# A change to a kernel

A Trainium2 kernel in Tile. Each change is traced through the code before it is run; then its result is given, and at the end why.

## The inputs

From the reference program:

~~~python
D_MODEL = 2048
BATCH = 1
SEQ = 512
DEPTH = 1
DEC_BATCH = 1
DEC_SEQ = 32
PAST_LEN = 256
CHUNK = 64
HEAD_DIM = 64
D_SB = D_MODEL // 2
D_RWKV = D_MODEL - D_SB
H_SB = D_SB // HEAD_DIM
H_RWKV = D_RWKV // HEAD_DIM
DECAY_LORA = 64
AAA_LORA = 64
GATE_LORA = 128
RWKV_COLS = 3 * D_RWKV + DECAY_LORA + AAA_LORA + GATE_LORA
IN_COLS = 3 * D_SB + RWKV_COLS
D_FF = ((8 * D_MODEL // 3 + 255) // 256) * 256
FFN_CONV = 3
Q_BLOCK = 128
RMS_EPS = 1e-6
LNX_EPS = 1e-5 * HEAD_DIM
kernel_name = 'hymba_stickbreak_rwkv7_convffn_step'
_first_inputs = setup_inputs
_narrow_inputs = setup_inputs
~~~

The reference program's inputs, by name, type and shape:

~~~text
x_prompt: float32 [1, 512, 2048]
x_sample: float32 [1, 32, 2048]
cache_sb_k: float32 [1, 1, 16, 256, 64]
cache_sb_v: float32 [1, 1, 16, 256, 64]
state_rwkv: float32 [1, 1, 16, 64, 64]
state_rwkv_shift: float32 [1, 1, 1, 3328]
state_ffn_conv: float32 [1, 1, 2, 5632]
norm1_g: float32 [1, 2048]
w_in: float32 [1, 2048, 6400]
q_norm_g: float32 [1, 64]
k_norm_g: float32 [1, 64]
sb_out_g: float32 [1, 16, 64]
mu_shift: float32 [1, 3328]
w0: float32 [1, 1024]
w2: float32 [1, 64, 1024]
a0: float32 [1, 1024]
a2: float32 [1, 64, 1024]
g2: float32 [1, 128, 1024]
k_k: float32 [1, 1024]
k_a: float32 [1, 1024]
r_k: float32 [1, 16, 64]
lnx_w: float32 [1, 1024]
lnx_b: float32 [1, 1024]
w_out: float32 [1, 2048, 2048]
norm2_g: float32 [1, 2048]
w_ffn_up: float32 [1, 2048, 5632]
w_ffn_gate: float32 [1, 2048, 5632]
ffn_conv_w: float32 [1, 3, 5632]
ffn_conv_b: float32 [1, 5632]
w_ffn_down: float32 [1, 5632, 2048]
~~~

## The kernel

This version passes the check below. Parts that the changes do not touch are left out, as marked.

~~~python
from contextlib import ExitStack
import concourse.bass as bass
import concourse.tile as tile
from concourse import mybir
from concourse._compat import with_exitstack
from concourse.masks import make_identity
F32 = mybir.dt.float32
F32R = mybir.dt.float32r
BF16 = mybir.dt.bfloat16
AF = mybir.ActivationFunctionType
ALU = mybir.AluOpType
PSUM = bass.MemoryType.PSUM
DRAM = bass.MemoryType.DRAM
P = 128
DM = 2048
SEQ = 512
DEC = 32
PAST = 256
T = SEQ + DEC
HT = T // 2
KB = DM // P
DFF = 5632
NFF = DFF // P
NH = 16
NP = 8
HD = 64
C = 64
NC_ = 9
TW = NC_ * C
RMS_EPS = 1e-6
LNX_EPS = 1e-5 * HD
NEG = -1.0e30
KAPPA = 0.6065306597126334
LN2 = 0.6931471805599453
HALVES = [slice(0, HT), slice(HT, T)]
@with_exitstack
def hymba_step(ctx: ExitStack, tc: tile.TileContext, A: dict, O: dict):
# ... lines 38 to 40 left out
    V = nc.vector
    G = nc.gpsimd
    uid = [0]
    def nm(s):
        uid[0] += 1
        return f"{s}_{uid[0]}"
    cst = ctx.enter_context(tc.tile_pool(name="cst", bufs=1))
    xp = ctx.enter_context(tc.tile_pool(name="xp", bufs=KB))
    wp = ctx.enter_context(tc.tile_pool(name="wp", bufs=2))
    pj = ctx.enter_context(tc.tile_pool(name="pj", bufs=2, space=PSUM))
    sp_ = ctx.enter_context(tc.tile_pool(name="sps", bufs=4, space=PSUM))
    dr = ctx.enter_context(tc.tile_pool(name="dr", bufs=1, space=DRAM))
    def ps1(shape=(P, 512)):
        return sp_.tile(list(shape), F32, tag="ps", name=nm("ps"), padded_shape=[P, 512])
    def mm(tok, out, lhsT, rhs, start, stop):
        i = nc.tensor.matmul(out, lhsT, rhs, start=start, stop=stop, skip_group_check=True)
        tc.stamp_issue_order_token(i.ins, tok)
        return i
    def tr(tok, out, in_, ident):
        i = nc.tensor.transpose(out, in_, ident)
        tc.stamp_issue_order_token(i.ins, tok)
        return i
    SETS = {AF.Exp: "natural_log_exp_and_others", AF.Ln: "natural_log_exp_and_others",
            AF.Tanh: "sigmoid_and_others", AF.Sigmoid: "sigmoid_and_others", AF.Silu: "silu_and_others"}
    tab = {"set": None, "load": None, "since": []}
    def order(later, earlier):
        tc.add_manual_dep(later, earlier.name,
                          mybir.DependencyInfo(mybir.DependencyClass.NoSync, mybir.DependencyReason.SCHED_ONLY),
                          reason="table set")
    def fn(out, in_, func, **kw):
        need = SETS[func]
        if need != tab["set"]:
            ld = nc.scalar.preload_act_table_set(need).ins
            for e in tab["since"]:
                order(ld, e)
            if tab["load"] is not None:
                order(ld, tab["load"])
            tab.update(set=need, load=ld, since=[])
        i = act(out, in_, func, **kw).ins
        order(i, tab["load"])
        tab["since"].append(i)
    ident = cst.tile([P, P], F32, name="ident")
    make_identity(nc, ident)
    blk = cst.tile([P, P], F32, name="blk")
# ... lines 85 to 87 left out
    cen = cst.tile([P, P], F32, name="cen")
    V.scalar_tensor_tensor(cen, blk, -1.0 / HD, ident, op0=ALU.mult, op1=ALU.add)
    ones = cst.tile([P, P], F32, name="ones")
    G.memset(ones, 1.0)
    negtri = cst.tile([P, P], F32R, name="negtri")
    negone = cst.tile([P, P], F32R, name="negone")
    tmp = cst.tile([P, P], F32, name="tmpc")
    G.affine_select(out=tmp, in_=ones, pattern=[[-1, P]], compare_op=ALU.is_ge, fill=0.0, base=0, channel_multiplier=1)
    V.tensor_scalar(negtri, tmp, -1.0, None, op0=ALU.mult)
    V.tensor_scalar(negone, ones, -1.0, None, op0=ALU.mult)
    identb = cst.tile([P, P], BF16, name="identb")
    V.tensor_copy(identb, ident)
    maskb = cst.tile([P, P], BF16, name="maskb")
    V.tensor_scalar(maskb, tmp, NEG, None, op0=ALU.mult)
    cm = cst.tile([P, P], F32, name="cm")
# ... lines 103 to 105 left out
        G.affine_select(out=cm[r, 0:64], in_=cm[r, 0:64], pattern=[[1, 64]], compare_op=ALU.is_gt, fill=0.0,
                        base=0, channel_multiplier=-1)
        G.affine_select(out=cm[r, 64:128], in_=cm[r, 64:128], pattern=[[1, 64]], compare_op=ALU.is_ge, fill=0.0,
                        base=0, channel_multiplier=-1)
    mA = cst.tile([P, 64], F32, name="mA")
    mB = cst.tile([P, 64], F32, name="mB")
# ... lines 112 to 119 left out
        G.affine_select(out=v, in_=v, pattern=[[1, 32]], compare_op=ALU.is_ge, fill=0.0, base=-16, channel_multiplier=0)
        G.affine_select(out=v, in_=v, pattern=[[0, 32]], compare_op=ALU.is_ge, fill=0.0, base=15, channel_multiplier=-1)
    cbias = cst.tile([P, 4], F32, name="cbias")
# ... lines 123 to 126 left out
    m16 = cst.tile([P, 4], F32, name="m16")
# ... lines 128 to 130 left out
        G.affine_select(out=v, in_=v, pattern=[[-16, 4]], compare_op=ALU.is_ge, fill=0.0, base=0, channel_multiplier=1)
        G.affine_select(out=v, in_=v, pattern=[[16, 4]], compare_op=ALU.is_ge, fill=0.0, base=15, channel_multiplier=-1)
    par = {}
    def params(rows):
        n = sum(b.shape[0] for _, b in rows)
        nat = cst.tile([P, P], F32, tag="parn", name=nm("parn"))
        off = 0
        dst = cst.tile([P, n], F32, name=nm("par"))
        for name, b in rows:
            dma(nat[off:off + b.shape[0], :], b)
            par[name] = dst[:, off:off + b.shape[0]]
            off += b.shape[0]
        pt = ps1()
        tr(nm("t"), pt[:, :n], nat[:n, :], ident[:n, :n])
        V.tensor_copy(dst, pt[:, :n])
    def r128(ap):
        return ap.rearrange("(n p) -> n p", p=P)
    xh, xl = [], []
    with tc.tile_pool(name="x0", bufs=5) as x0:
        xs_t = []
        tiles = [(A["x_prompt"][0, P * i:P * i + P, :], P) for i in range(4)] + [(A["x_sample"][0], DEC)]
        raws = []
        for src, n in tiles:
            xr = x0.tile([P, DM], F32, tag="xr", name=nm("xr"))
# ... lines 155 to 161 left out
        for (src, n), xr in zip(tiles, raws):
            xs = x0.tile([P, DM], F32, tag="xs", name=nm("xs"))
            ss = x0.tile([P, 4], F32, tag="ss", name=nm("ss"))
            act(xs[:n], xr[:n], AF.Square, accum_out=ss[:n, 0:1])
            fn(ss[:n, 1:2], ss[:n, 0:1], AF.Ln, scale=1.0 / DM, bias=eps_b[:n])
            fn(ss[:n, 2:3], ss[:n, 1:2], AF.Exp, scale=-0.5)
            V.tensor_scalar(xs[:n], xr[:n], ss[:n, 2:3], None, op0=ALU.mult)
            xs_t.append((xs, n))
        for kb in range(KB):
            pt = ps1()
            pt2 = ps1()
            tk = nm("t")
            for i, (xs, n) in enumerate(xs_t):
                o = pt[:, P * i:P * i + P] if i < 4 else pt2[:, :n]
                tr(tk, o, xs[:n, kb * P:kb * P + P], ident[:n, :n])
            h = xp.tile([P, T], F32R, tag="xh", name=nm("xh"))
            l = xp.tile([P, T], F32R, tag="xl", name=nm("xl"))
# ... lines 179 to 191 left out
    nat = cst.tile([P, P], F32, tag="parn", name=nm("parn"))
# ... lines 193 to 197 left out
    qkg = cst.tile([P, 2], F32, name="qkg")
    V.tensor_scalar(qkg[:, 0:1], pt[:, 0:1], 0.125, None, op0=ALU.mult)
    V.tensor_copy(qkg[:, 1:2], pt[:, 1:2])
    oka = cst.tile([P, NP], F32, name="oka")
    V.tensor_scalar(oka, par["ka"], -1.0, 1.0, op0=ALU.mult, op1=ALU.add)
    def load_w(w, row0, n, c0):
        with tc.high_priority():
            raw = wp.tile([P, n, P], F32, tag="wr", name=nm("wr"), bufs=3, padded_shape=[P, 8, P])
            hi = wp.tile([P, n, P], F32R, tag="wh", name=nm("wh"), padded_shape=[P, 8, P])
            lo = wp.tile([P, n, P], F32R, tag="wl", name=nm("wl"), padded_shape=[P, 8, P])
            dma(raw, w[row0:row0 + n * P, c0:c0 + P].rearrange("(k p) n -> p k n", p=P))
            nc.scalar.copy(hi, raw)
            V.tensor_tensor(lo, raw, hi.bitcast(F32), op=ALU.subtract)
        return hi, lo
    def project(w, c0, row0, nk, rh, rl):
        ps = pj.tile([P, 2, 512], F32, tag="pj", name=nm("pj"))
        tok = nm("pj")
        k = 0
        while k < nk:
            n = min(8, nk - k)
            hi, lo = load_w(w, row0 + k * P, n, c0)
            for q in range(n):
                kk = k + q
                for t, s in enumerate(HALVES):
                    mm(tok, ps[:, t, :HT], hi[:, q, :], rh[kk][:, s], kk == 0, False)
                    mm(tok, ps[:, t, :HT], hi[:, q, :], rl[kk][:, s], False, False)
                for t, s in enumerate(HALVES):
                    mm(tok, ps[:, t, :HT], lo[:, q, :], rh[kk][:, s], False, kk == nk - 1)
            k += n
        return ps
    w_in = A["w_in"][0]
    side = tc.tile_pool(name="side", bufs=1)
    pool = side.__enter__()
    def tt(dtype=F32, w=TW):
        return pool.tile([P, w], dtype, tag="t", name=nm("t"), bufs=20, padded_shape=[P, TW])
    def sm(shape, tag, bufs=2, dtype=F32):
        return pool.tile(shape, dtype, tag=tag, name=nm(tag), bufs=bufs)
    shout = cst.tile([P, 2, 26], F32, name="shout")
    def shift_mix(ps, b, dst=None):
        x = tt()
        with tc.high_priority():
            G.memset(x[:, 0:1], 0.0)
            V.tensor_copy(x[:, SEQ + 1:SEQ + 2], par["sh"][:, b:b + 1])
            nc.scalar.copy(x[:, 1:1 + HT], ps[:, 0, :HT])
            nc.scalar.copy(x[:, 1 + HT:1 + SEQ], ps[:, 1, :SEQ - HT])
            V.tensor_copy(x[:, SEQ + 2:T + 2], ps[:, 1, SEQ - HT:HT])
        G.tensor_copy(shout[:, 0, b:b + 1], x[:, SEQ:SEQ + 1])
        G.tensor_copy(shout[:, 1, b:b + 1], x[:, T + 1:T + 2])
        d = tt()
        G.tensor_tensor(d[:, :T + 1], x[:, 0:T + 1], x[:, 1:T + 2], op=ALU.subtract)
        if dst is None:
            dst = tt()
        m = par["mu"][:, b:b + 1]
        V.scalar_tensor_tensor(dst[:, :SEQ], d[:, :SEQ], m, x[:, 1:1 + SEQ], op0=ALU.mult, op1=ALU.add)
        V.scalar_tensor_tensor(dst[:, SEQ:T], d[:, SEQ + 1:T + 1], m, x[:, SEQ + 2:T + 2], op0=ALU.mult, op1=ALU.add)
        return dst
    def headsum(src, lhsT=None, n=T):
        lhsT = blk if lhsT is None else lhsT
        out = []
        h0 = (n // 2) if n > 512 else n
        for a in range(0, n, h0):
            p = ps1()
            mm(nm("hs"), p[:, :h0], lhsT, src[:, a:a + h0], True, True)
            out.append((p, slice(a, a + h0), h0))
        return out
    dpad = pool.tile([P, 16, 32], F32, name="dpad")
    G.memset(dpad, 0.0)
    smask = pool.tile([P, NC_, C], F32, name="smask")
    G.memset(smask, 1.0)
    G.memset(smask[:, :, 0:1], 0.0)
    lin = pool.tile([P, T], F32, name="lin")
    gin = pool.tile([P, T], F32, name="gin")
    ps = project(w_in, 48 * P + 0, 0, KB, xh, xl)
# ... lines 271 to 273 left out
    ps = project(w_in, 49 * P, 0, KB, xh, xl)
    x = shift_mix(ps, 25)
    fn(gin, x[:, :T], AF.Sigmoid)
    ocat = dr.tile([16, P, T], F32, name="ocat", bufs=1)
    def sigmoid(ps_list, bias):
        e = tt()
        m = tt()
# ... lines 281 to 289 left out
        return out
    def c3(ap, w=C):
        return ap.rearrange("p (c t) -> p c t", t=w)
    CH = [(0, 5), (5, 9)]
    def rwkv_prep(p):
        S = {}
# ... lines 296 to 309 left out
        G.tensor_tensor(sig, cum, sig, op=ALU.subtract)
        eexc, einc, eneg = tt(), tt(), tt()
        fn(eexc, sig, AF.Exp, scale=-KAPPA)
        fn(einc, cum, AF.Exp, scale=-KAPPA)
        fn(eneg, cum, AF.Exp, scale=KAPPA)
        xr = shift_mix(project(w_in, (24 + p) * P, 0, KB, xh, xl), p)
        G.memset(xr[:, T:], 0.0)
        AR = sm([P, NC_, 2, C], "AR", 1)
# ... lines 318 to 320 left out
        sq = tt()
        act(sq, xk, AF.Square, scale=par["kk"][:, p:p + 1])
        rn = tt()
# ... lines 324 to 329 left out
        G.memset(kkn[:, T:], 0.0)
        V.scalar_tensor_tensor(AR[:, :, 0, :], c3(kkn), -1.0, c3(eexc), op0=ALU.mult, op1=ALU.mult)
        kp = tt()
        V.tensor_scalar(kp, a, par["ka"][:, p:p + 1], oka[:, p:p + 1], op0=ALU.mult, op1=ALU.add)
        G.tensor_tensor(kp, kp, xk, op=ALU.mult)
        G.tensor_tensor(a, a, kkn, op=ALU.mult)
        TIL = sm([P, NC_, 2, C], "TH")
        for h in range(2):
            r = slice(64 * h, 64 * h + 64)
            V.tensor_tensor(TIL[r, :, h, :], c3(a[r]), c3(eneg[r]), op=ALU.mult)
            V.tensor_tensor(TIL[r, :, 1 - h, :], c3(kp[r]), c3(eneg[r]), op=ALU.mult)
        HAT = sm([P, NC_, P], "TH")
        pc = sm([P, NC_, 1], "pc")
        G.tensor_copy(pc, c3(einc)[:, :, C - 1:C])
        V.tensor_tensor(HAT, TIL.rearrange("p c u t -> p c (u t)"), pc.to_broadcast([P, NC_, P]), op=ALU.mult)
        V.scalar_tensor_tensor(kp[:, :T], xr[:, :T], par["rk"][:, p:p + 1], kp[:, :T], op0=ALU.mult, op1=ALU.mult)
        vx = sm([P, C + TW], "vx", 1)
        xv = vx[:, C:]
        shift_mix(project(w_in, (40 + p) * P, 0, KB, xh, xl), 16 + p, dst=xv)
        G.memset(xv[:, T:], 0.0)
        G.memset(vx[:, 0:C], 0.0)
        bon = tt()
        for q, s, n in headsum(kp):
            V.tensor_tensor(bon[:, s], q[:, :n], xv[:, s], op=ALU.mult)
        S.update(AR=AR, TIL=TIL, HAT=HAT, vx=vx, bon=bon, pc=pc)
        return S
    def rwkv_amat(p, S):
        AR, TIL, HAT, vx = S["AR"], S["TIL"], S["HAT"], S["vx"]
        AM = [sm([P, NC_, P], f"AM{h}", 1) for h in range(2)]
        N = tt()
        N3 = c3(N)
        for h in range(2):
            r = slice(64 * h, 64 * h + 64)
            for c0 in range(0, NC_, 4):
                n = min(4, NC_ - c0)
                q = ps1()
                tk = nm("am")
                for c in range(n):
                    mm(tk, q[:, c * P:c * P + P], TIL[r, c0 + c].rearrange("p u t -> p (u t)"),
                       AR[r, c0 + c].rearrange("p u t -> p (u t)"), True, True)
                V.tensor_tensor(AM[h][:, c0:c0 + n, :], c3(q, P)[:, :n, :],
                                cm[:, None, :].to_broadcast([P, n, P]), op=ALU.mult)
            V.tensor_copy(N3[r], AM[h][r, :, 0:C])
            nc.scalar.copy(AM[h][r, :, 0:C], AR[r, :, 0, :])
        D3 = dpad.rearrange("p k c -> p c k")[:, 0:NC_, :]
        V.tensor_scalar(D3, N3[:, :, 0:16], m16[:, 0:1], None, op0=ALU.mult)
        for i in range(1, 4):
            V.scalar_tensor_tensor(D3, N3[:, :, 16 * i:16 * i + 16], m16[:, i:i + 1], D3, op0=ALU.mult, op1=ALU.add)
        E = tt(w=512).rearrange("p (a b c) -> p a b c", a=16, b=2)
        flat = lambda x: x.rearrange("p a b c -> p (a b c)")
        V.transpose(out=flat(E), in_=dpad.rearrange("p k c -> p (k c)"))
        X = tt(w=512).rearrange("p (a b c) -> p a b c", a=16, b=2)
        G.memset(X, 0.0)
        G.affine_select(out=X, in_=X, pattern=[[1, 16], [0, 2], [-1, 16]], compare_op=ALU.not_equal, fill=1.0, base=0,
                        channel_multiplier=0)
        t2 = tt(w=512).rearrange("p (a b c) -> p a b c", a=16, b=2)
        for j in range(15, 0, -1):
            w = 16 - j
            V.tensor_tensor(t2[:, 0:w, :, 0:j], E[:, j:j + 1, :, 0:j].to_broadcast([P, w, 2, j]),
                            X[:, j:16, :, j:j + 1].to_broadcast([P, w, 2, j]), op=ALU.mult)
            V.tensor_tensor(X[:, j:16, :, 0:j], X[:, j:16, :, 0:j], t2[:, 0:w, :, 0:j], op=ALU.add)
        XT = tt(w=512).rearrange("p (a b c) -> p a b c", a=16, b=2)
        G.tensor_copy(XT.rearrange("p r i k -> p k i r"), X)
        M, MT = tt(), tt()
        for src, dst in ((X, M), (XT, MT)):
            Z = tt(w=512).rearrange("p (k c) -> p k c", k=16)
            V.transpose(out=Z.rearrange("p k c -> p (k c)"), in_=flat(src))
            for i in range(4):
                G.tensor_scalar(c3(dst)[:, :, 16 * i:16 * i + 16], Z.rearrange("p k c -> p c k")[:, 0:NC_, :],
                                m16[:, i:i + 1], None, op0=ALU.mult)
        NA, NB = tt(), tt()
        G.tensor_tensor(c3(NA), N3, mA[:, None, :].to_broadcast([P, NC_, C]), op=ALU.mult)
        G.tensor_tensor(c3(NB), N3, mB[:, None, :].to_broadcast([P, NC_, C]), op=ALU.mult)
        def prod(L, R, fin):
            for a, b in CH:
                q = ps1()
                tk = nm("iv")
                for c in range(a, b):
                    for h in range(2):
                        r = slice(64 * h, 64 * h + 64)
                        mm(tk, q[r, (c - a) * C:(c - a + 1) * C], c3(L)[r, c, :], c3(R)[r, c, :], True, True)
                fin(q[:, :(b - a) * C], slice(a * C, b * C))
        GA = tt()
        prod(NA, MT, lambda q, s: nc.scalar.copy(GA[:, s], q))
        M2, M2T = tt(), tt()
        prod(GA, M, lambda q, s: V.tensor_tensor(M2[:, s], q, M[:, s], op=ALU.add))
        prod(M, GA, lambda q, s: V.tensor_tensor(M2T[:, s], q, MT[:, s], op=ALU.add))
        GB = tt()
        prod(NB, M2T, lambda q, s: nc.scalar.copy(GB[:, s], q))
        MI = tt()
        prod(GB, M2, lambda q, s: V.tensor_tensor(MI[:, s], q, M2[:, s], op=ALU.add))
        BK = sm([P, NC_, P], "BK", 1)
        for c0 in range(0, NC_, 4):
            n = min(4, NC_ - c0)
            q = ps1()
            tk = nm("bk")
            for c in range(n):
                tr(tk, q[:, c * P:c * P + P], HAT[:, c0 + c, :], ident)
            nc.scalar.copy(BK[:, c0:c0 + n, :], c3(q, P)[:, :n, :])
        XV = [sm([P, NC_, 2, C], f"XV{h}", 1) for h in range(2)]
        for w0_ in range(0, 10, 4):
            n = min(4, 10 - w0_)
            q = ps1()
            tk = nm("vt")
            for w in range(n):
                ww = w0_ + w
                if ww < 9:
                    tr(tk, q[:, w * P:w * P + P], vx[:, ww * C:ww * C + 2 * C], ident)
                else:
                    tr(tk, q[0:64, w * P:w * P + P], vx[:, ww * C:ww * C + C], ident)
# ... lines 440 to 445 left out
            for u in range(2):
                V.tensor_copy(XV[1][0:64, a - 1:w0_ + n - 1, u, :], q3[0:64, a - w0_:n, 64:128])
        S.update(AM=AM, MI=MI, BK=BK, XV=XV)
    def rwkv_chain(p, S):
        AR, AM, MI, BK, XV, pc = S["AR"], S["AM"], S["MI"], S["BK"], S["XV"], S["pc"]
        R = [slice(0, 64), slice(64, 128)]
        q = ps1()
        st_in = sm([64, 2, HD], "stin")
        dma(st_in, A["state_rwkv"][0, 0, 2 * p:2 * p + 2].rearrange("h v k -> v h k"))
        tr(nm("st"), q[:, :64], st_in.rearrange("v h k -> v (h k)"), ident[0:64, 0:64])
        for h in range(2):
            G.memset(XV[h][R[h], 0, 0, :], 0.0)
            nc.scalar.copy(XV[h][R[h], 8, 0, :], q[R[h], :64])
        stout = sm([P, 2, C], "stout", 2)
        for c in range(NC_):
            q = ps1()
            tk = nm("ru")
            for h in range(2):
                mm(tk, q[R[h], 0:C], AM[h][:, c, 0:C], XV[h][:, c, 0, :], True, True)
            ru = sm([P, C], "ru")
            V.tensor_copy(ru, q[:, 0:C])
            q2 = ps1()
            tk = nm("uu")
            for h in range(2):
                mm(tk, q2[R[h], 0:C], c3(MI)[R[h], c, :], ru[R[h], :], True, True)
            nc.scalar.copy(XV[0][R[0], c, 1, :], q2[R[0], 0:C])
            V.tensor_copy(XV[1][R[1], c, 1, :], q2[R[1], 0:C])
            q3 = ps1()
            tk = nm("xx")
            for h in range(2):
                mm(tk, q3[R[h], 0:C], BK[:, c, 64 * h:64 * h + 64], XV[h][:, c, 1, :], True, True)
            for h in range(2):
                dst = XV[h][R[h], c + 1, 0, :] if c < 7 else stout[R[h], c - 7, :]
                V.scalar_tensor_tensor(dst, XV[h][R[h], c, 0, :], pc[R[h], c, :], q3[R[h], 0:C], op0=ALU.mult,
                                       op1=ALU.add)
        q = ps1()
        tk = nm("so")
        so = sm([64, 2, P], "so")
        for u in range(2):
            tr(tk, q[0:64, u * P:u * P + P], stout[:, u, :], ident)
        V.tensor_copy(so.rearrange("v u k -> v (u k)"), q[0:64, 0:2 * P])
        dma(O["rwkv_prompt"][0, 0, 2 * p:2 * p + 2].rearrange("h v k -> v h k"), so[:, 0, :].rearrange("v (h k) -> v h k", h=2))
        dma(O["rwkv_sample"][0, 0, 2 * p:2 * p + 2].rearrange("h v k -> v h k"), so[:, 1, :].rearrange("v (h k) -> v h k", h=2))
        y = tt()
        for a, b in CH:
            q = ps1()
            tk = nm("y")
            for c in range(a, b):
                for h in range(2):
                    o = q[R[h], (c - a) * C:(c - a + 1) * C]
                    mm(tk, o, XV[h][R[h], c, 0, :], AR[R[h], c, 1, :], True, False)
                    mm(tk, o, XV[h][:, c, 1, :], AM[h][:, c, C:2 * C], False, True)
            nc.scalar.copy(y[:, a * C:b * C], q[:, :(b - a) * C])
        sq, yc, rs = tt(), tt(), tt()
        for q, s, n in headsum(y, cen):
            act(sq[:, s], q[:, :n], AF.Square)
            V.tensor_copy(yc[:, s], q[:, :n])
        for q, s, n in headsum(sq):
            fn(rs[:, s], q[:, :n], AF.Ln, scale=1.0 / HD, bias=lnx_b_)
        fn(rs[:, :T], rs[:, :T], AF.Exp, scale=-0.5)
# ... lines 506 to 512 left out
    SIDE = 4000
    prev = None
    for p in range(NP):
        S = rwkv_prep(p)
# ... lines 517 to 521 left out
    with tc.high_priority(SIDE):
        rwkv_chain(*prev)
    cv = [sm([P, NH, HD], f"AM{b}", 1) for b in range(2)]
    zs = sm([P, 2, NH * DEC], "XV0", 1)
    vn = sm([DEC, NH, HD], "XV1", 1)
    zn = tt()
    for b in range(2):
        dma(cv[b], A["cache_sb_v"][0, 0, :, b * P:b * P + P, :].rearrange("h t d -> t h d"))
    def attn_prep(p):
        out = {}
        for j, b in (("q", 0), ("k", 8)):
            ps = project(w_in, (b + p) * P, 0, KB, xh, xl)
            x = tt()
            sq = tt()
            with tc.high_priority():
                for t, s in enumerate(HALVES):
                    nc.scalar.copy(x[:, s], ps[:, t, :HT])
                    act(sq[:, s], ps[:, t, :HT], AF.Square)
            rn = tt()
            for q, s, n in headsum(sq):
                fn(rn[:, s], q[:, :n], AF.Ln, scale=1.0 / HD, bias=eps_b)
            fn(rn[:, :T], rn[:, :T], AF.Exp, scale=-0.5)
            g = qkg[:, 0:1] if j == "q" else qkg[:, 1:2]
            V.scalar_tensor_tensor(x[:, :T], x[:, :T], g, rn[:, :T], op0=ALU.mult, op1=ALU.mult)
            out[j] = x
        ps = project(w_in, (16 + p) * P, 0, KB, xh, xl)
        v = tt()
        with tc.high_priority():
            for t, s in enumerate(HALVES):
                nc.scalar.copy(v[:, s], ps[:, t, :HT])
        for j, src in (("k", out["k"]), ("v", v)):
            tm = sm([P, 5, P], "TH")
            q = ps1()
            q2 = ps1()
            tk = nm("kt")
            for i in range(4):
# ... lines 558 to 570 left out
        ck = sm([P, 2, 2, HD], "ck")
# ... lines 572 to 574 left out
        tk = nm("ck")
# ... lines 576 to 590 left out
    def softplus_split(z, n, pr=P):
        e = tt(w=n)
        act(e[:pr], z, AF.Abs)
        fn(e[:pr], e[:pr], AF.Exp, scale=-1.0)
        fn(e[:pr], e[:pr], AF.Ln, bias=1.0)
        V.scalar_tensor_tensor(e[:pr], z, 0.0, e[:pr], op0=ALU.max, op1=ALU.add)
        h = tt(F32R, n)
        l = tt(F32R, n)
        G.tensor_copy(h[:pr], e[:pr])
        G.tensor_tensor(l[:pr], e[:pr], h[:pr].bitcast(F32), op=ALU.subtract)
        return h, l
    ZPOS = [(0, 0), (1, 0), (2, 0), (1, 384)]
    ZW = [512, 384, 256, 128]
    ZN = [512, 512, 256]
    def out_norm(o, n, g, dst):
        sq = tt(w=n)
        act(sq, o, AF.Square)
        rn = tt(w=n)
        for q, s, m in headsum(sq, n=n):
            fn(rn[:, s], q[:, :m], AF.Ln, scale=1.0 / HD, bias=eps_b)
        fn(rn, rn, AF.Exp, scale=-0.5)
        V.scalar_tensor_tensor(dst, o, g, rn, op0=ALU.mult, op1=ALU.mult)
    def attn_main(p, D):
        vt = D["vt"]
        ob = None
        atts = []
        for h in range(2):
            r = slice(64 * h, 64 * h + 64)
            zb = [ps1() for _ in range(3)]
            tks = [nm("z") for _ in range(3)]
            for b in range(4):
                k, o = ZPOS[b]
                mm(tks[k], zb[k][:, o:o + ZW[b]], D["k"][r, b * P:b * P + P], D["q"][r, b * P:SEQ], b < 3, False)
                mm(tks[k], zb[k][:, o:o + P], identb, maskb, False, False)
            sp = [softplus_split(zb[k][:, :ZN[k]], ZN[k]) for k in range(3)]
            at = []
            for b in range(4):
                k, o = ZPOS[b]
                for b2 in range(3, b - 1, -1):
                    k2, o2 = ZPOS[b2]
                    w = ZW[b2]
                    L = negtri if b2 == b else negone
                    d = zb[k][:, o + ZW[b] - w:o + ZW[b]]
                    for part in sp[k2]:
                        mm(tks[k], d, L, part[:, o2:o2 + w], False, False)
            for k in range(3):
                a = tt(w=ZN[k])
                fn(a, zb[k][:, :ZN[k]], AF.Exp)
                at.append(a)
            atts.append(at)
        ob = ps1()
        for h in range(2):
            r = slice(64 * h, 64 * h + 64)
            tk = nm("pv")
            for b in range(4):
                k, o = ZPOS[b]
                mm(tk, ob[r, b * P:SEQ], vt[:, b, 64 * h:64 * h + 64], atts[h][k][:, o:o + ZW[b]], b == 0, b == 3)
        oo = tt(w=SEQ)
        nc.scalar.copy(oo, ob)
        out_norm(oo, SEQ, par["so"][:, p:p + 1], oo)
        dma(ocat[p, :, 0:SEQ], oo)
    prev = None
    for p in range(NP):
        D = attn_prep(p)
# ... lines 655 to 659 left out
    W = NH * DEC
    zn3 = zn[0:DEC, :W].rearrange("j (h i) -> j h i", i=DEC)
    G.affine_select(out=zn3, in_=zn3, pattern=[[0, NH], [1, DEC]], compare_op=ALU.is_gt, fill=NEG, base=0,
                    channel_multiplier=-1)
    spl = [softplus_split(zs[:, b, :], W) for b in range(2)] + [softplus_split(zn[0:DEC, :W], W, DEC)]
    at = []
    for b in range(3):
        q = ps1()
        tk = nm("zz")
        first = True
        for b2 in range(2, b - 1, -1):
            L = negtri if b2 == b else negone
            kr = P if b2 < 2 else DEC
            for part in spl[b2]:
                mm(tk, q[:, :W], L[0:kr, :], part[0:kr, :W], first, False)
                first = False
        a = tt(w=W)
        if b < 2:
            V.tensor_tensor(a, q[:, :W], zs[:, b, :], op=ALU.add)
            fn(a, a, AF.Exp)
        else:
            V.tensor_tensor(a[0:DEC], q[0:DEC, :W], zn[0:DEC, :W], op=ALU.add)
            fn(a[0:DEC], a[0:DEC], AF.Exp)
# ... lines 683 to 686 left out
        tk = nm("pv")
# ... lines 688 to 694 left out
    sq = tt(w=NP * DEC)
    act(sq, os_, AF.Square)
    rn = tt(w=NP * DEC)
    for q, s, m in headsum(sq, n=NP * DEC):
        fn(rn, q[:, :m], AF.Ln, scale=1.0 / HD, bias=eps_b)
    fn(rn, rn, AF.Exp, scale=-0.5)
    V.tensor_tensor(os_, os_, rn, op=ALU.mult)
# ... lines 702 to 711 left out
    fp = ctx.enter_context(tc.tile_pool(name="ffn", bufs=1, reuse_waits="tile"))
    def ft(w=548, dtype=F32, tag="f", bufs=6):
        return fp.tile([P, w], dtype, tag=tag, name=nm(tag), bufs=bufs)
    oh, ol = [], []
    for kb in range(KB):
        raw = ft(T)
        dma(raw[:, :T], ocat[kb])
        h = xp.tile([P, T], F32R, tag="xh", name=nm("oh"))
        l = xp.tile([P, T], F32R, tag="xl", name=nm("ol"))
# ... lines 721 to 724 left out
    x1 = fp.tile([P, KB, T], F32, name="x1")
    sacc = fp.tile([P, T], F32, name="sacc")
    rs2 = fp.tile([P, T], F32, name="rs2")
    gh, gl = [], []
    for m in range(KB):
        ms = slice(m * P, m * P + P)
        xr = fp.tile([P, 5, P], F32, tag="xr2", name=nm("xr2"), bufs=2)
        dma(xr[:, 0:4, :], A["x_prompt"][0, :, ms].rearrange("(i t) f -> t i f", t=P))
        dma(xr[0:DEC, 4, :], A["x_sample"][0, :, ms])
        q, q2 = ps1(), ps1()
        tk = nm("xt")
# ... lines 736 to 740 left out
        ps = project(A["w_out"][0], m * P, 0, KB, oh, ol)
# ... lines 742 to 744 left out
        sq = ft(T)
# ... lines 746 to 750 left out
        h = xp.tile([P, T], F32R, tag="xh", name=nm("gh"))
        l = xp.tile([P, T], F32R, tag="xl", name=nm("gl"))
# ... lines 753 to 761 left out
    fn(rs2, rs2, AF.Exp, scale=-0.5)
    cvout = fp.tile([P, 2, 2, NFF], F32, name="cvout")
    SEG = [(0, 0, HT, 0), (1, 0, SEQ - HT, HT), (1, SEQ - HT, HT, SEQ)]
    def ffn_block(f):
# ... lines 766 to 790 left out
        h = fp.tile([P, T], F32R, tag="hh", name=nm("hh"), bufs=9)
        l = fp.tile([P, T], F32R, tag="hl", name=nm("hl"), bufs=9)
# ... lines 793 to 819 left out
    for u, name in enumerate(("conv_prompt", "conv_sample")):
        q = ps1()
        tr(nm("cv"), q[0:88, 0:P], cvout[:, u].rearrange("p w f -> p (w f)"), ident)
        co = fp.tile([88, P], F32, tag="co", name=nm("co"), bufs=2)
# ... lines 824 to 826 left out
_INS = ["x_prompt", "x_sample", "cache_sb_k", "cache_sb_v", "state_rwkv", "state_rwkv_shift", "state_ffn_conv",
# ... lines 828 to 830 left out
_OUTS = [("y_prompt", (1, 512, 2048)), ("y_sample", (1, 32, 2048)),
# ... lines 832 to 835 left out
def kernel(**inputs):
# ... lines 837 to 843 left out
    for name in _INS:
        a = _np.ascontiguousarray(inputs[name])
        arrays[f"in_{name}"] = a
        args[name] = nc.dram_tensor(f"in_{name}", a.shape, _mybir.dt.from_np(a.dtype), kind="ExternalInput").ap()
    for name, shape in _OUTS:
        outs[name] = nc.dram_tensor(f"out_{name}", shape, _mybir.dt.float32, kind="ExternalOutput").ap()
# ... lines 850 to 854 left out
~~~

## The check

Each version is built for the chip and then run in the instruction-level simulator with its race detector on. The run must end, and the outputs must be finite and agree with the reference within bounds. A version can fail by a data race, a semaphore race, a deadlock, NaN or inf, wrong values, a read of memory that it has not written, or a refusal by the build. The simulator fills memory that was never written with NaN and refuses most reads of bytes that still belong to an earlier tile. Tile gives a tile its slot at its first write; tiles of one tag take their slots in the order in which the code first writes them, while other ready work may be reordered; a deadlock over slots is found when the kernel is built.

## Change 1, to the kernel above

~~~diff
--- before.py
+++ after.py
@@ -48,10 +48,10 @@
     xp = ctx.enter_context(tc.tile_pool(name="xp", bufs=KB))
     wp = ctx.enter_context(tc.tile_pool(name="wp", bufs=2))
     pj = ctx.enter_context(tc.tile_pool(name="pj", bufs=2, space=PSUM))
-    sp_ = ctx.enter_context(tc.tile_pool(name="sps", bufs=4, space=PSUM))
+    sp_ = ctx.enter_context(tc.tile_pool(name="sps", bufs=2, space=PSUM))
     dr = ctx.enter_context(tc.tile_pool(name="dr", bufs=1, space=DRAM))
-    def ps1(shape=(P, 512)):
-        return sp_.tile(list(shape), F32, tag="ps", name=nm("ps"), padded_shape=[P, 512])
+    def ps1(tag="pa"):
+        return sp_.tile([P, 512], F32, tag=tag, name=nm(tag))
     def mm(tok, out, lhsT, rhs, start, stop):
         i = nc.tensor.matmul(out, lhsT, rhs, start=start, stop=stop, skip_group_check=True)
         tc.stamp_issue_order_token(i.ins, tok)
@@ -169,7 +169,7 @@
             xs_t.append((xs, n))
         for kb in range(KB):
             pt = ps1()
-            pt2 = ps1()
+            pt2 = ps1("pb")
             tk = nm("t")
             for i, (xs, n) in enumerate(xs_t):
                 o = pt[:, P * i:P * i + P] if i < 4 else pt2[:, :n]
@@ -200,11 +200,12 @@
     V.tensor_copy(qkg[:, 1:2], pt[:, 1:2])
     oka = cst.tile([P, NP], F32, name="oka")
     V.tensor_scalar(oka, par["ka"], -1.0, 1.0, op0=ALU.mult, op1=ALU.add)
+    WN = 4
     def load_w(w, row0, n, c0):
         with tc.high_priority():
-            raw = wp.tile([P, n, P], F32, tag="wr", name=nm("wr"), bufs=3, padded_shape=[P, 8, P])
-            hi = wp.tile([P, n, P], F32R, tag="wh", name=nm("wh"), padded_shape=[P, 8, P])
-            lo = wp.tile([P, n, P], F32R, tag="wl", name=nm("wl"), padded_shape=[P, 8, P])
+            raw = wp.tile([P, n, P], F32, tag="wr", name=nm("wr"), bufs=4, padded_shape=[P, WN, P])
+            hi = wp.tile([P, n, P], F32R, tag="wh", name=nm("wh"), bufs=3, padded_shape=[P, WN, P])
+            lo = wp.tile([P, n, P], F32R, tag="wl", name=nm("wl"), bufs=3, padded_shape=[P, WN, P])
             dma(raw, w[row0:row0 + n * P, c0:c0 + P].rearrange("(k p) n -> p k n", p=P))
             nc.scalar.copy(hi, raw)
             V.tensor_tensor(lo, raw, hi.bitcast(F32), op=ALU.subtract)
@@ -214,7 +215,7 @@
         tok = nm("pj")
         k = 0
         while k < nk:
-            n = min(8, nk - k)
+            n = min(WN, nk - k)
             hi, lo = load_w(w, row0 + k * P, n, c0)
             for q in range(n):
                 kk = k + q
@@ -228,28 +229,30 @@
     w_in = A["w_in"][0]
     side = tc.tile_pool(name="side", bufs=1)
     pool = side.__enter__()
-    def tt(dtype=F32, w=TW):
-        return pool.tile([P, w], dtype, tag="t", name=nm("t"), bufs=20, padded_shape=[P, TW])
+    BUFS = {"t": 10, "e": 2, "m": 6, "y": 4, "b": 4}
+    def tt(dtype=F32, w=TW, tag="t"):
+        return pool.tile([P, w], dtype, tag=tag, name=nm(tag), bufs=BUFS[tag], padded_shape=[P, TW])
     def sm(shape, tag, bufs=2, dtype=F32):
         return pool.tile(shape, dtype, tag=tag, name=nm(tag), bufs=bufs)
     shout = cst.tile([P, 2, 26], F32, name="shout")
+    om = cst.tile([P, 26], F32, name="om")
+    V.tensor_scalar(om, par["mu"], -1.0, 1.0, op0=ALU.mult, op1=ALU.add)
     def shift_mix(ps, b, dst=None):
-        x = tt()
+        x = tt(tag="e")
+        if dst is None:
+            dst = tt()
         with tc.high_priority():
             G.memset(x[:, 0:1], 0.0)
-            V.tensor_copy(x[:, SEQ + 1:SEQ + 2], par["sh"][:, b:b + 1])
-            nc.scalar.copy(x[:, 1:1 + HT], ps[:, 0, :HT])
-            nc.scalar.copy(x[:, 1 + HT:1 + SEQ], ps[:, 1, :SEQ - HT])
+            G.tensor_copy(x[:, SEQ + 1:SEQ + 2], par["sh"][:, b:b + 1])
+            V.tensor_copy(x[:, 1:1 + HT], ps[:, 0, :HT])
+            V.tensor_copy(x[:, 1 + HT:1 + SEQ], ps[:, 1, :SEQ - HT])
             V.tensor_copy(x[:, SEQ + 2:T + 2], ps[:, 1, SEQ - HT:HT])
+            act(dst[:, :T].rearrange("p (u t) -> p u t", u=2), ps[:, :, :HT], AF.Copy, scale=om[:, b:b + 1])
         G.tensor_copy(shout[:, 0, b:b + 1], x[:, SEQ:SEQ + 1])
         G.tensor_copy(shout[:, 1, b:b + 1], x[:, T + 1:T + 2])
-        d = tt()
-        G.tensor_tensor(d[:, :T + 1], x[:, 0:T + 1], x[:, 1:T + 2], op=ALU.subtract)
-        if dst is None:
-            dst = tt()
         m = par["mu"][:, b:b + 1]
-        V.scalar_tensor_tensor(dst[:, :SEQ], d[:, :SEQ], m, x[:, 1:1 + SEQ], op0=ALU.mult, op1=ALU.add)
-        V.scalar_tensor_tensor(dst[:, SEQ:T], d[:, SEQ + 1:T + 1], m, x[:, SEQ + 2:T + 2], op0=ALU.mult, op1=ALU.add)
+        V.scalar_tensor_tensor(dst[:, :SEQ], x[:, :SEQ], m, dst[:, :SEQ], op0=ALU.mult, op1=ALU.add)
+        V.scalar_tensor_tensor(dst[:, SEQ:T], x[:, SEQ + 1:T + 1], m, dst[:, SEQ:T], op0=ALU.mult, op1=ALU.add)
         return dst
     def headsum(src, lhsT=None, n=T):
         lhsT = blk if lhsT is None else lhsT
@@ -333,36 +336,34 @@
         V.tensor_scalar(kp, a, par["ka"][:, p:p + 1], oka[:, p:p + 1], op0=ALU.mult, op1=ALU.add)
         G.tensor_tensor(kp, kp, xk, op=ALU.mult)
         G.tensor_tensor(a, a, kkn, op=ALU.mult)
-        TIL = sm([P, NC_, 2, C], "TH")
+        TIL = sm([P, NC_, 2, C], "TH", 1)
         for h in range(2):
             r = slice(64 * h, 64 * h + 64)
             V.tensor_tensor(TIL[r, :, h, :], c3(a[r]), c3(eneg[r]), op=ALU.mult)
             V.tensor_tensor(TIL[r, :, 1 - h, :], c3(kp[r]), c3(eneg[r]), op=ALU.mult)
-        HAT = sm([P, NC_, P], "TH")
         pc = sm([P, NC_, 1], "pc")
         G.tensor_copy(pc, c3(einc)[:, :, C - 1:C])
-        V.tensor_tensor(HAT, TIL.rearrange("p c u t -> p c (u t)"), pc.to_broadcast([P, NC_, P]), op=ALU.mult)
         V.scalar_tensor_tensor(kp[:, :T], xr[:, :T], par["rk"][:, p:p + 1], kp[:, :T], op0=ALU.mult, op1=ALU.mult)
         vx = sm([P, C + TW], "vx", 1)
         xv = vx[:, C:]
         shift_mix(project(w_in, (40 + p) * P, 0, KB, xh, xl), 16 + p, dst=xv)
         G.memset(xv[:, T:], 0.0)
         G.memset(vx[:, 0:C], 0.0)
-        bon = tt()
+        bon = tt(tag="b")
         for q, s, n in headsum(kp):
             V.tensor_tensor(bon[:, s], q[:, :n], xv[:, s], op=ALU.mult)
-        S.update(AR=AR, TIL=TIL, HAT=HAT, vx=vx, bon=bon, pc=pc)
+        S.update(AR=AR, TIL=TIL, vx=vx, bon=bon, pc=pc)
         return S
     def rwkv_amat(p, S):
-        AR, TIL, HAT, vx = S["AR"], S["TIL"], S["HAT"], S["vx"]
+        AR, TIL, vx = S["AR"], S["TIL"], S["vx"]
         AM = [sm([P, NC_, P], f"AM{h}", 1) for h in range(2)]
-        N = tt()
+        N = tt(tag="m")
         N3 = c3(N)
         for h in range(2):
             r = slice(64 * h, 64 * h + 64)
             for c0 in range(0, NC_, 4):
                 n = min(4, NC_ - c0)
-                q = ps1()
+                q = ps1("pb")
                 tk = nm("am")
                 for c in range(n):
                     mm(tk, q[:, c * P:c * P + P], TIL[r, c0 + c].rearrange("p u t -> p (u t)"),
@@ -371,57 +372,59 @@
                                 cm[:, None, :].to_broadcast([P, n, P]), op=ALU.mult)
             V.tensor_copy(N3[r], AM[h][r, :, 0:C])
             nc.scalar.copy(AM[h][r, :, 0:C], AR[r, :, 0, :])
+        HAT = TIL.rearrange("p c u t -> p c (u t)")
+        V.tensor_tensor(HAT, HAT, S["pc"].to_broadcast([P, NC_, P]), op=ALU.mult)
         D3 = dpad.rearrange("p k c -> p c k")[:, 0:NC_, :]
         V.tensor_scalar(D3, N3[:, :, 0:16], m16[:, 0:1], None, op0=ALU.mult)
         for i in range(1, 4):
             V.scalar_tensor_tensor(D3, N3[:, :, 16 * i:16 * i + 16], m16[:, i:i + 1], D3, op0=ALU.mult, op1=ALU.add)
-        E = tt(w=512).rearrange("p (a b c) -> p a b c", a=16, b=2)
+        E = tt(w=512, tag="m").rearrange("p (a b c) -> p a b c", a=16, b=2)
         flat = lambda x: x.rearrange("p a b c -> p (a b c)")
         V.transpose(out=flat(E), in_=dpad.rearrange("p k c -> p (k c)"))
-        X = tt(w=512).rearrange("p (a b c) -> p a b c", a=16, b=2)
+        X = tt(w=512, tag="m").rearrange("p (a b c) -> p a b c", a=16, b=2)
         G.memset(X, 0.0)
         G.affine_select(out=X, in_=X, pattern=[[1, 16], [0, 2], [-1, 16]], compare_op=ALU.not_equal, fill=1.0, base=0,
                         channel_multiplier=0)
-        t2 = tt(w=512).rearrange("p (a b c) -> p a b c", a=16, b=2)
+        t2 = tt(w=512, tag="m").rearrange("p (a b c) -> p a b c", a=16, b=2)
         for j in range(15, 0, -1):
             w = 16 - j
             V.tensor_tensor(t2[:, 0:w, :, 0:j], E[:, j:j + 1, :, 0:j].to_broadcast([P, w, 2, j]),
                             X[:, j:16, :, j:j + 1].to_broadcast([P, w, 2, j]), op=ALU.mult)
             V.tensor_tensor(X[:, j:16, :, 0:j], X[:, j:16, :, 0:j], t2[:, 0:w, :, 0:j], op=ALU.add)
-        XT = tt(w=512).rearrange("p (a b c) -> p a b c", a=16, b=2)
+        XT = tt(w=512, tag="m").rearrange("p (a b c) -> p a b c", a=16, b=2)
         G.tensor_copy(XT.rearrange("p r i k -> p k i r"), X)
-        M, MT = tt(), tt()
+        M, MT = tt(tag="m"), tt(tag="m")
         for src, dst in ((X, M), (XT, MT)):
-            Z = tt(w=512).rearrange("p (k c) -> p k c", k=16)
+            Z = tt(w=512, tag="m").rearrange("p (k c) -> p k c", k=16)
             V.transpose(out=Z.rearrange("p k c -> p (k c)"), in_=flat(src))
             for i in range(4):
                 G.tensor_scalar(c3(dst)[:, :, 16 * i:16 * i + 16], Z.rearrange("p k c -> p c k")[:, 0:NC_, :],
                                 m16[:, i:i + 1], None, op0=ALU.mult)
-        NA, NB = tt(), tt()
+        NA, NB = tt(tag="m"), tt(tag="m")
         G.tensor_tensor(c3(NA), N3, mA[:, None, :].to_broadcast([P, NC_, C]), op=ALU.mult)
         G.tensor_tensor(c3(NB), N3, mB[:, None, :].to_broadcast([P, NC_, C]), op=ALU.mult)
         def prod(L, R, fin):
             for a, b in CH:
-                q = ps1()
+                q = ps1("pb")
                 tk = nm("iv")
                 for c in range(a, b):
                     for h in range(2):
                         r = slice(64 * h, 64 * h + 64)
                         mm(tk, q[r, (c - a) * C:(c - a + 1) * C], c3(L)[r, c, :], c3(R)[r, c, :], True, True)
                 fin(q[:, :(b - a) * C], slice(a * C, b * C))
-        GA = tt()
+        GA = tt(tag="m")
         prod(NA, MT, lambda q, s: nc.scalar.copy(GA[:, s], q))
-        M2, M2T = tt(), tt()
+        M2, M2T = tt(tag="m"), tt(tag="m")
         prod(GA, M, lambda q, s: V.tensor_tensor(M2[:, s], q, M[:, s], op=ALU.add))
         prod(M, GA, lambda q, s: V.tensor_tensor(M2T[:, s], q, MT[:, s], op=ALU.add))
-        GB = tt()
+        GB = tt(tag="m")
         prod(NB, M2T, lambda q, s: nc.scalar.copy(GB[:, s], q))
-        MI = tt()
+        MI = tt(tag="b")
         prod(GB, M2, lambda q, s: V.tensor_tensor(MI[:, s], q, M2[:, s], op=ALU.add))
         BK = sm([P, NC_, P], "BK", 1)
         for c0 in range(0, NC_, 4):
             n = min(4, NC_ - c0)
-            q = ps1()
+            q = ps1("pb")
             tk = nm("bk")
             for c in range(n):
                 tr(tk, q[:, c * P:c * P + P], HAT[:, c0 + c, :], ident)
@@ -429,7 +432,7 @@
         XV = [sm([P, NC_, 2, C], f"XV{h}", 1) for h in range(2)]
         for w0_ in range(0, 10, 4):
             n = min(4, 10 - w0_)
-            q = ps1()
+            q = ps1("pb")
             tk = nm("vt")
             for w in range(n):
                 ww = w0_ + w
@@ -449,7 +452,7 @@
     def rwkv_chain(p, S):
         AR, AM, MI, BK, XV, pc = S["AR"], S["AM"], S["MI"], S["BK"], S["XV"], S["pc"]
         R = [slice(0, 64), slice(64, 128)]
-        q = ps1()
+        q = ps1("pb")
         st_in = sm([64, 2, HD], "stin")
         dma(st_in, A["state_rwkv"][0, 0, 2 * p:2 * p + 2].rearrange("h v k -> v h k"))
         tr(nm("st"), q[:, :64], st_in.rearrange("v h k -> v (h k)"), ident[0:64, 0:64])
@@ -458,19 +461,19 @@
             nc.scalar.copy(XV[h][R[h], 8, 0, :], q[R[h], :64])
         stout = sm([P, 2, C], "stout", 2)
         for c in range(NC_):
-            q = ps1()
+            q = ps1("pb")
             tk = nm("ru")
             for h in range(2):
                 mm(tk, q[R[h], 0:C], AM[h][:, c, 0:C], XV[h][:, c, 0, :], True, True)
             ru = sm([P, C], "ru")
             V.tensor_copy(ru, q[:, 0:C])
-            q2 = ps1()
+            q2 = ps1("pb")
             tk = nm("uu")
             for h in range(2):
                 mm(tk, q2[R[h], 0:C], c3(MI)[R[h], c, :], ru[R[h], :], True, True)
             nc.scalar.copy(XV[0][R[0], c, 1, :], q2[R[0], 0:C])
             V.tensor_copy(XV[1][R[1], c, 1, :], q2[R[1], 0:C])
-            q3 = ps1()
+            q3 = ps1("pb")
             tk = nm("xx")
             for h in range(2):
                 mm(tk, q3[R[h], 0:C], BK[:, c, 64 * h:64 * h + 64], XV[h][:, c, 1, :], True, True)
@@ -478,7 +481,7 @@
                 dst = XV[h][R[h], c + 1, 0, :] if c < 7 else stout[R[h], c - 7, :]
                 V.scalar_tensor_tensor(dst, XV[h][R[h], c, 0, :], pc[R[h], c, :], q3[R[h], 0:C], op0=ALU.mult,
                                        op1=ALU.add)
-        q = ps1()
+        q = ps1("pb")
         tk = nm("so")
         so = sm([64, 2, P], "so")
         for u in range(2):
@@ -486,9 +489,9 @@
         V.tensor_copy(so.rearrange("v u k -> v (u k)"), q[0:64, 0:2 * P])
         dma(O["rwkv_prompt"][0, 0, 2 * p:2 * p + 2].rearrange("h v k -> v h k"), so[:, 0, :].rearrange("v (h k) -> v h k", h=2))
         dma(O["rwkv_sample"][0, 0, 2 * p:2 * p + 2].rearrange("h v k -> v h k"), so[:, 1, :].rearrange("v (h k) -> v h k", h=2))
-        y = tt()
+        y = tt(tag="y")
         for a, b in CH:
-            q = ps1()
+            q = ps1("pb")
             tk = nm("y")
             for c in range(a, b):
                 for h in range(2):
@@ -496,7 +499,7 @@
                     mm(tk, o, XV[h][R[h], c, 0, :], AR[R[h], c, 1, :], True, False)
                     mm(tk, o, XV[h][:, c, 1, :], AM[h][:, c, C:2 * C], False, True)
             nc.scalar.copy(y[:, a * C:b * C], q[:, :(b - a) * C])
-        sq, yc, rs = tt(), tt(), tt()
+        sq, yc, rs = tt(tag="y"), tt(tag="y"), tt(tag="y")
         for q, s, n in headsum(y, cen):
             act(sq[:, s], q[:, :n], AF.Square)
             V.tensor_copy(yc[:, s], q[:, :n])
@@ -524,14 +527,14 @@
     cv = [sm([P, NH, HD], f"AM{b}", 1) for b in range(2)]
     zs = sm([P, 2, NH * DEC], "XV0", 1)
     vn = sm([DEC, NH, HD], "XV1", 1)
-    zn = tt()
+    zn = tt(tag="b")
     for b in range(2):
         dma(cv[b], A["cache_sb_v"][0, 0, :, b * P:b * P + P, :].rearrange("h t d -> t h d"))
     def attn_prep(p):
         out = {}
         for j, b in (("q", 0), ("k", 8)):
             ps = project(w_in, (b + p) * P, 0, KB, xh, xl)
-            x = tt()
+            x = tt(tag="e")
             sq = tt()
             with tc.high_priority():
                 for t, s in enumerate(HALVES):
@@ -542,15 +545,16 @@
                 fn(rn[:, s], q[:, :n], AF.Ln, scale=1.0 / HD, bias=eps_b)
             fn(rn[:, :T], rn[:, :T], AF.Exp, scale=-0.5)
             g = qkg[:, 0:1] if j == "q" else qkg[:, 1:2]
-            V.scalar_tensor_tensor(x[:, :T], x[:, :T], g, rn[:, :T], op0=ALU.mult, op1=ALU.mult)
-            out[j] = x
+            y = tt()
+            V.scalar_tensor_tensor(y[:, :T], x[:, :T], g, rn[:, :T], op0=ALU.mult, op1=ALU.mult)
+            out[j] = y
         ps = project(w_in, (16 + p) * P, 0, KB, xh, xl)
-        v = tt()
+        v = tt(tag="e")
         with tc.high_priority():
             for t, s in enumerate(HALVES):
                 nc.scalar.copy(v[:, s], ps[:, t, :HT])
         for j, src in (("k", out["k"]), ("v", v)):
-            tm = sm([P, 5, P], "TH")
+            tm = sm([P, 5, P], "TH" if j == "k" else "AR", 1)
             q = ps1()
             q2 = ps1()
             tk = nm("kt")
@@ -594,14 +598,15 @@
         fn(e[:pr], e[:pr], AF.Exp, scale=-1.0)
         fn(e[:pr], e[:pr], AF.Ln, bias=1.0)
         V.scalar_tensor_tensor(e[:pr], z, 0.0, e[:pr], op0=ALU.max, op1=ALU.add)
-        h = tt(F32R, n)
-        l = tt(F32R, n)
+        h = tt(F32R, n, "m")
+        l = tt(F32R, n, "m")
         G.tensor_copy(h[:pr], e[:pr])
         G.tensor_tensor(l[:pr], e[:pr], h[:pr].bitcast(F32), op=ALU.subtract)
         return h, l
-    ZPOS = [(0, 0), (1, 0), (2, 0), (1, 384)]
+    GRP = [(3, 2), (1,), (0,)]
     ZW = [512, 384, 256, 128]
-    ZN = [512, 512, 256]
+    ZPOS = {3: (0, 0), 2: (0, 128), 1: (1, 0), 0: (2, 0)}
+    ZN = [384, 384, 512]
     def out_norm(o, n, g, dst):
         sq = tt(w=n)
         act(sq, o, AF.Square)
@@ -612,40 +617,33 @@
         V.scalar_tensor_tensor(dst, o, g, rn, op0=ALU.mult, op1=ALU.mult)
     def attn_main(p, D):
         vt = D["vt"]
-        ob = None
-        atts = []
-        for h in range(2):
-            r = slice(64 * h, 64 * h + 64)
-            zb = [ps1() for _ in range(3)]
-            tks = [nm("z") for _ in range(3)]
-            for b in range(4):
-                k, o = ZPOS[b]
-                mm(tks[k], zb[k][:, o:o + ZW[b]], D["k"][r, b * P:b * P + P], D["q"][r, b * P:SEQ], b < 3, False)
-                mm(tks[k], zb[k][:, o:o + P], identb, maskb, False, False)
-            sp = [softplus_split(zb[k][:, :ZN[k]], ZN[k]) for k in range(3)]
-            at = []
-            for b in range(4):
-                k, o = ZPOS[b]
-                for b2 in range(3, b - 1, -1):
-                    k2, o2 = ZPOS[b2]
-                    w = ZW[b2]
-                    L = negtri if b2 == b else negone
-                    d = zb[k][:, o + ZW[b] - w:o + ZW[b]]
-                    for part in sp[k2]:
-                        mm(tks[k], d, L, part[:, o2:o2 + w], False, False)
-            for k in range(3):
-                a = tt(w=ZN[k])
-                fn(a, zb[k][:, :ZN[k]], AF.Exp)
-                at.append(a)
-            atts.append(at)
         ob = ps1()
         for h in range(2):
             r = slice(64 * h, 64 * h + 64)
-            tk = nm("pv")
-            for b in range(4):
-                k, o = ZPOS[b]
-                mm(tk, ob[r, b * P:SEQ], vt[:, b, 64 * h:64 * h + 64], atts[h][k][:, o:o + ZW[b]], b == 0, b == 3)
-        oo = tt(w=SEQ)
+            sp = []
+            tkv = nm("pv")
+            for k, bs in enumerate(GRP):
+                zb = ps1("pb")
+                tk = nm("z")
+                for b in bs:
+                    o = ZPOS[b][1]
+                    mm(tk, zb[:, o:o + ZW[b]], D["k"][r, b * P:b * P + P], D["q"][r, b * P:SEQ], b == bs[0], False)
+                    mm(tk, zb[:, o:o + P], identb, maskb, False, False)
+                sp.append(softplus_split(zb[:, :ZN[k]], ZN[k]))
+                for b in bs:
+                    o = ZPOS[b][1]
+                    for b2 in range(3, b - 1, -1):
+                        k2, o2 = ZPOS[b2]
+                        w = ZW[b2]
+                        L = negtri if b2 == b else negone
+                        for part in sp[k2]:
+                            mm(tk, zb[:, o + ZW[b] - w:o + ZW[b]], L, part[:, o2:o2 + w], False, False)
+                a = tt(w=ZN[k], tag="y")
+                fn(a, zb[:, :ZN[k]], AF.Exp)
+                for b in bs:
+                    o = ZPOS[b][1]
+                    mm(tkv, ob[r, b * P:SEQ], vt[:, b, 64 * h:64 * h + 64], a[:, o:o + ZW[b]], b == 3, b == 0)
+        oo = tt(w=SEQ, tag="b")
         nc.scalar.copy(oo, ob)
         out_norm(oo, SEQ, par["so"][:, p:p + 1], oo)
         dma(ocat[p, :, 0:SEQ], oo)
@@ -673,7 +671,7 @@
             for part in spl[b2]:
                 mm(tk, q[:, :W], L[0:kr, :], part[0:kr, :W], first, False)
                 first = False
-        a = tt(w=W)
+        a = tt(w=W, tag="y")
         if b < 2:
             V.tensor_tensor(a, q[:, :W], zs[:, b, :], op=ALU.add)
             fn(a, a, AF.Exp)
~~~

### Trace

1. The diff, hunk by hunk.
 - `sp_` goes from 4 bufs of one tag to 2 bufs each of `pa` (default) and `pb`.
 - Start-up `pt2` moves to `pb`.
 - `load_w`/`project`: blocks of 4 instead of 8, bufs 4/3/3.
 - `tt` gets tags t10, e2, m6, y4, b4. `shift_mix` is rewritten with new `om`.
 - `rwkv_prep`: `TH` has 1 buf, `HAT` is gone, `bon` moves to `b`.
 - `rwkv_amat`: `HAT` is made in place over `TIL`; `m`, `b` and `pb` tags.
 - `rwkv_chain`: `pb` and `y` tags.
 - `attn_prep`: `x`, `v` in `e`, result in `t`; `tm` in `TH` (k) or `AR` (v), 1 buf each.
 - `softplus_split`: h, l in `m`. `attn_main`: three groups with `zb` in `pb`, `ob` in `pa` opened early. Decode `a` in `y`.

2. PSUM banks. `pj`: 2 bufs × [P,2,512] F32 = 4 banks. `pa` 2 + `pb` 2 = 4. Total 8 of 8, which fits.

3. Weights. nk=16, WN=4: k = 0, 4, 8, 12. Start is at kk=0 only. The last block has q=3, kk=15, stop on the lo product. Each block needs one slot of each weight tag, so it closes.

4. `shift_mix` values. dst = (1-mu)·x[t] from PSUM, plus mu·x[t-1]. `dst[:, :T]` splits as 2×272, matching `ps[:, :, :HT]`. Column 0 gets mu·0, column 511 gets x[511] (token 510), column 512 gets x[513] (the `sh` state), column 543 gets x[544]. These equal the old formula. `om` is [P,26], and mu has 3328/128 = 26 columns, written by `params` before use. ACT may read PSUM across banks in fp32. The only new GpSimd op works on SBUF, not PSUM. Values close.

5. `HAT` in place. All `am` matmuls read `TIL` before the `tensor_tensor` in code, so the overwrite is a tracked write after read. Later readers (`BK` transposes) want the scaled value. `TIL` is not read in `rwkv_chain`. No fault.

6. Do 6 `m` slots suffice in `rwkv_amat`? First writes: N, E, X, t2, XT, Z1 fill all 6. M takes E's slot, Z2 takes t2's, MT takes X's. Then N, M, MT, NA, NB are live (5), and N goes. GA: M, MT, NA, NB, GA. M2, M2T: M, MT, NB, GA, M2, M2T = 6. GB follows once M, MT or GA is free. It closes exactly.

7. `b` and `y`: bon(p-1), MI(p-1), bon(p), MI(p) = 4. The printed chain uses y, sq, yc, rs = 4. Lines 506-512 are left out. `AR` with one buf: AR(p) waits for chain(p-1), whose printed tiles use `pb`, `y`, the two-slot `stin`, `stout`, `ru` and `so`, and `pa` for headsum. The printed producers of AR(p) are SBUF tiles, so the wait holds no `pa` bank. The printed `t` tiles held (a, eexc, einc, eneg, xr, xk, kkn, kp) are 8 of 10. No cycle is visible here.

8. Space. `side`: t-type tiles grow from 20 to 26 × 2304 = +13824; `TH` -4608; `wp` 28672 → 20480 = -8192; `om` +128 (104 padded to 32s). Net +1152 bytes. The total cannot be formed because tiles are left out; growth is small.

9. `attn_main` arithmetic. Group 0: b=3 at 0:128 starts the bank, b=2 at 128:384 starts without the flag. The Trainium skill's PSUM page says the first matmul with the flag clears the bits of the whole bank × quadrants, so b=2 overwrites. Then b=2,b2=3 targets 256:384 and b2=2 targets 128:384, both right. `ob`: b=3 starts 384:512; b=2 overwrites 256:384 and adds to 384:512; b=0 ends. Heads use rows 0:64 and 64:128, different quadrants. Values close. Six `m` tiles per head match 6 slots.

10. Now `tm`. Is a one-buffer `AR` slot enough for v? `attn_main` reads `vt = D["vt"]` as `vt[:, b, 64 * h:64 * h + 64]` for b 0..3, which fits `tm` [P,5,P] for j == "v". The line storing it in D is among the left-out ones, but no other tile printed in `attn_prep` has this form. `prev = None` followed by `D = attn_prep(p)` at the head of the loop shows the one-stage delay: main(p-1) comes after prep(p). Lines 655-659 are left out.

11. Trip p=0: vt(0) takes the `AR` slot once chain(7) has finished with AR. It stays live until main(0)'s last pv matmul.
 Trip p=1, prep(1): k uses `TH`. Then for v, `tm` wants `AR`, which still holds vt(0). Before that, `q = ps1()` and `q2 = ps1()` take the two `pa` banks: blocks 0..3 fill 512 columns of q, and the 32-row sample block goes to q2. Those banks are released only after their copies into vt(1). The copy lines are left out, but the transposes have to be evacuated into `tm`.

12. Can main(0) free vt(0) first? Its pv matmuls write `ob = ps1()`, tag `pa`. First writes within a tag follow code order, so ob(0) comes after q and q2 of prep(1), and after any `pa` of the `ck` part. High priority does not alter that. Both `pa` banks are held, so ob(0) gets none.
 The ring is: vt(1) waits for release of vt(0); vt(0) waits for pv matmuls into ob(0); ob(0) waits for a `pa` bank; the banks wait for copies into vt(1). It closes.

13. Did the earlier version have this ring? `TH` had 2 bufs for both k and v: vt(0) held one, and k(1)'s tile in the other was free after its own use, so vt(1) could take that one. The single `AR` slot removes this. Formerly `ps` also had 4 banks. The escape of the second `TH` slot is gone.

14. Other attention tags. `e`: x, x, v with 2 slots, each released inside prep. `t`: D(p-1) 2 + D(p) 2 + sq, rn, e is about 7 of 10. `y`: one `a` per group. These add no fault.

15. Weighing. Arithmetic, PSUM flags and the `m` budget close. The slot ring of steps 11-12 occurs on every schedule if main(p-1) follows prep(p) in code, as the printed `prev` pattern indicates; it would be found at build time, before any value is computed. Space is a minor alternative. The forecast is a deadlock over slots.

Verdict before the run: it deadlocks (chance of passing: 12 in 100).

### Result

The version deadlocked.

~~~text
DeadlockException: Deadlock detected!
Tile pb_2228_9361 (needed by I-9362, InstMatmult from kernel.py::56) is waiting for a slot of tag 'pb' of pool 'sps' (bufs=2); all of that tag's slots are held by pb_2216_9316, pb_2222_9340.
Tile ck_2444_10481 (needed by I-10482, InstDMACopy from kernel.py::577) is waiting for a slot of tag 'ck' of pool 'side' (bufs=2); all of that tag's slots are held by ck_2206_9295, ck_2325_9888.
Tile AR_2202_9281 (needed by I-9289, InstTensorCopy from kernel.py::564) is waiting for a slot of tag 'AR' of pool 'side' (bufs=1); all of that tag's slots are held by AR_2127_8836.
Tile pa_2207_9298 (needed by I-9299, InstMatmult from kernel.py::60) is waiting for a slot of tag 'pa' of pool 'sps' (bufs=2); all of that tag's slots are held by pa_2203_9282, pa_2204_9283.
Tile pj_2302_9737 (needed by I-9744, InstMatmult from kernel.py::56) is waiting for a slot of tag 'pj' of pool 'pj' (bufs=2); all of that tag's slots are held by pj_2258_9463, pj_2280_9600.
Tile wh_2314_9829 (needed by I-9832, InstTensorCopy from kernel.py::210) is waiting for a slot of tag 'wh' of pool 'wp' (bufs=3); all of that tag's slots are held by wh_2305_9739, wh_2308_9769, wh_2311_9799.
Tile wr_2388_10147 (needed by I-10150, InstDMACopy from kernel.py::209) is waiting for a slot of tag 'wr' of pool 'wp' (bufs=4); all of that tag's slots are held by wr_2313_9828, wr_2379_10057, wr_2382_10087, wr_2385_10117.
If the tiles on a line above must be live at the same time, raise bufs= for their tag or give some of them another tag.
  line 848, in kernel: with _tile.TileContext(nc) as tc:
~~~

## Trying a fix

Steps 11 and 12 found this ring: `AR_2202` is vt(1), `AR_2127` is vt(0), `pa_2203` and `pa_2204` are `q` and `q2`, and `pa_2207` heads the queue before `ob`. A second slot for v is needed; `vx` has exactly 640 columns and costs no space.

~~~diff
--- before.py
+++ after.py
@@ -555,5 +555,5 @@
                 nc.scalar.copy(v[:, s], ps[:, t, :HT])
         for j, src in (("k", out["k"]), ("v", v)):
-            tm = sm([P, 5, P], "TH" if j == "k" else "AR", 1)
+            tm = sm([P, 5, P], "TH" if j == "k" else ("AR", "vx")[p % 2], 1)
             q = ps1()
             q2 = ps1()
~~~

vt(p) and vt(p-1) now lie in different slots, and main(p-2) stands before prep(p) in the code, so each slot is free in time. The `pa` banks then drain and `ob` follows. No bytes are added. The risks are a left-out line that also uses `vx`, a left-out decode part that needs more than two `pa` banks, and the SBUF total. These leave a pass likelier than not. Chance of passing: 75 in 100.

The patched version passed the check.

The run confirms the repair in the simulator; the patched version was not run on a chip. The patch cures the ring: consecutive v tiles no longer share one slot, and the one-slot tags and the two `pa` banks stay. It gives up nothing of the change and adds no bytes. That `pa_2207` comes before `ob` follows from the tile numbers: `ob` is named just before the `pv` token and the first `zb`, which is `pb_2216`, so it has number 2214. That no left-out line makes a conflicting use of `vx` is not printed; the pass bears it out for this check.

## Why change 1 failed

The rule that decides the case comes from the check's text: tiles of one tag are first written in code order, so a later `ob` cannot pass an earlier `pa` tile, whatever its priority. A value kept for the next trip's `attn_main` therefore needs a slot that the next `attn_prep` does not ask for, unless `attn_main` can finish with it without a slot or bank, of any tag, that it can get only once `attn_prep` has written its tile in that slot. Before the change `TH` had two slots and `ps` four banks.

On a chip. The build stops while the instructions are being ordered, so no program exists and nothing reaches a chip.

The trace in hindsight. The forecast was right, and by the real cause. Steps 10 to 12 decided it and hold. The message names all of their ring but `ob`, and shows another `pa` tile waiting first, which step 12 had allowed for with the `ck` part.

Recounts hold: 8 PSUM banks, +1152 bytes in step 8, six `m` slots in step 6. Steps 10 to 12 rested on left-out lines for the one-trip delay and the copies into `tm`; the tile numbers and the tensor copy needing the waiting `AR` tile support both. Step 7 also rested on left-out lines; the patched version's pass settles its doubt about the `AR`, `t` and `y` slots, as well as step 8's doubt about space.

To carry over. When a tile that outlives a pipelined stage is left with fewer slots, check whether the code writes the tile that will take its slot before the old one's last reader. Check too whether that reader needs a slot, of any tag and in SBUF or PSUM, that is freed only once the new tile has been written.
